# A change to a kernel

A Trainium2 kernel in raw Bass. Each change is traced through the code before it is run; then its result is given, and at the end why.

## The inputs

From the reference program:

~~~python
D_MODEL = 1024
BATCH = 1
SEQ = 512
DEPTH = 2
N_MIXERS = 2
N_CONV_LAYERS = (DEPTH + 1) // 2
N_ATTN_LAYERS = DEPTH // 2
CONV_WIDTH = 3
N_HEADS = 16
HEAD_DIM = D_MODEL // N_HEADS
GRID_W = 64
WIN_H_MAX = 8
WIN_W = 16
D_FF = 4 * D_MODEL
NORM_EPS = 1e-6
kernel_name = "hybrid_shortconv_natten2d_encoder"
_drawn_inputs = setup_inputs
def setup_inputs(seed: int = 0) -> dict:
    key = jax.random.key(seed)
    ks = jax.random.split(key, 16)
    d = D_MODEL
    f32 = jnp.float32
    nrm = lambda k, shp, s: jax.random.normal(k, shp, f32) * s
    return {
        "x": nrm(ks[0], (BATCH, SEQ, d), 1.0),
        "norm_mix": 1.0 + nrm(ks[1], (DEPTH, d), 0.05),
        "conv_w_in": nrm(ks[2], (N_CONV_LAYERS, d, 3 * d), d ** -0.5),
        "conv_w": nrm(ks[3], (N_CONV_LAYERS, CONV_WIDTH, d), CONV_WIDTH ** -0.5),
        "conv_w_out": nrm(ks[4], (N_CONV_LAYERS, d, d), d ** -0.5),
        "attn_w_qkv": nrm(ks[5], (N_ATTN_LAYERS, d, 3 * d), d ** -0.5),
        "attn_rpb": nrm(ks[6], (N_ATTN_LAYERS, N_HEADS, 2 * WIN_H_MAX - 1, 2 * WIN_W - 1), 0.5),
        "attn_w_o": nrm(ks[7], (N_ATTN_LAYERS, d, d), d ** -0.5),
        "norm_mlp": 1.0 + nrm(ks[8], (DEPTH, d), 0.05),
        "mlp_w_up": nrm(ks[9], (DEPTH, d, D_FF), d ** -0.5),
        "mlp_w_down": nrm(ks[10], (DEPTH, D_FF, d), D_FF ** -0.5),
        "norm_final": 1.0 + nrm(ks[11], (d,), 0.05),
    }
def setup_inputs(seed=0):
    import zlib
    import numpy as np
    out = dict(_drawn_inputs(seed))
    spreads = {}
    factors = {}
    for name, (base, spread) in spreads.items():
        noise = np.random.default_rng([zlib.crc32(name.encode()), seed]).standard_normal(out[name].shape)
        drawn = base * np.exp(spread * noise) if base else spread * noise
        out[name] = __import__('jax').numpy.asarray(drawn.astype(out[name].dtype))
    for name, factor in factors.items():
        out[name] = (out[name] * factor).astype(out[name].dtype)
    return out
~~~

## The kernel

This version passes the check below. Parts that the changes do not touch are left out, as marked.

~~~python
import concourse.bass as bass
from concourse import mybir
from contextlib import ExitStack
P = 128
D = 1024
SEQ = 512
KT = D // P
HEADS = 16
HD = D // HEADS
ROWS, GW, WIN = 8, 64, 16
CHUNKS = 4
EPS = 1e-6
W_CV = 0
W_B = 16
W_OUT = 24
W_MLP0 = 38
W_V = W_MLP0 + 22 * CHUNKS
W_QK = W_V + 8
W_WO = W_QK + 16
W_MLP1 = W_WO + 8
W_END = W_MLP1 + 22 * CHUNKS
SLOTS = 4
X_SLOTS = 4
NORMAL = ("P1", "P2", "P6", "P5", "P7", "P3", "P4")
LAST = ("P1", "P2", "P5", "P6", "P3", "P7", "P4")
N_SECOND = 1 + 2 * CHUNKS
ENDS = (0, CHUNKS, 2 * CHUNKS)
STARTS = (0, 1, CHUNKS + 1)
FIRST_BANK = {"P1": 0, "P6": 0, "P7": 0, "P4": 0, "P5": 2, "P3": 2, "P2": 4}
X_SLOT_OF = {"P1": 0, "P2": 1, "P6": 2, "P5": 3}
TARGET = {"P1": (0, 0), "P2": (0, 0), "P6": (0, 1), "P5": (1, 1), "P7": (1, 1), "P3": (0, 1), "P4": (1, 0)}
KEYS = [(0, 23), (8, 31), (24, 31), (40, 24)]
HALVES = [(0, 1), (2, 3)]
CHUNKS_OF = [[(ROWS * c0, P), (ROWS * c0 + P, ROWS * nk - P)] for c0, nk in KEYS]
PROB_W = max(2 * ROWS * (KEYS[a][1] + KEYS[b][1]) for a, b in HALVES)
BIAS_W = ROWS * (23 + 31 + 24)
MASKED = -1e30
def second_first(tc):
    if tc == 0:
        return W_OUT
    return W_MLP0 + 22 * (tc - 1) + 8 if tc <= CHUNKS else W_MLP1 + 22 * (tc - 1 - CHUNKS) + 8
def up_unit(n, c, m):
    return (W_MLP0 if n == 0 else W_MLP1) + 22 * c + m
# ... lines 44 to 55 left out
UNIT_OF_RING = [w for w in range(W_END) if ring_of(w) is not None]
def order_of(tc):
    return LAST if tc in ENDS else NORMAL
# ... lines 59 to 62 left out
ADDS_WO = 16 + 12 * CHUNKS + 4
def adds_after(tc, name):
    order = order_of(tc)
    done = order[:order.index(name) + 1]
    n = sum(2 for p in done if p != "P2" or tc in ENDS) + (2 if tc in ENDS and "P7" in done else 0)
    return adds_before(tc) + n
def first_bank(tc, name):
    return 2 if name == "P4" and tc in ENDS else FIRST_BANK[name]
def x_index(tc, pos):
    return X_SLOT_OF.get(order_of(tc)[pos], pos)
def product_end(tc, pos):
    return second_first(tc) + 2 * pos + 2
def encoder(nc, x, x_tok, wave, weights, blocks, small, gains, rpb, out):
    f32, f32r = mybir.dt.float32, mybir.dt.float32r
    ALU, ACT = mybir.AluOpType, mybir.ActivationFunctionType
    ctx = ExitStack()
    with ctx:
        def sb(name, shape, dt=f32):
            return ctx.enter_context(nc.sbuf_tensor(name, shape, dt))
        def sem(name):
            return ctx.enter_context(nc.semaphore(name))
        xs = sb("xs", [P, 4, D])
        a_h = sb("a_h", [P, KT, SEQ], f32r)
        a_l = sb("a_l", [P, KT, SEQ], f32r)
# ... lines 87 to 92 left out
        gb = sb("gb", [P, D])
# ... lines 94 to 97 left out
        nrm = sb("nrm", [P, 6, 4])
# ... lines 99 to 101 left out
        def stage(k):
            return raw_all[:, 4 * P * k:4 * P * (k + 1)].rearrange("p (s n) -> p s n", s=4)
        def first_form(t, w):
            return t[:, w % SLOTS, :].rearrange("p (k n) -> p k n", k=KT)
        def second_form(t, w):
            return t[:, w % SLOTS, :].rearrange("p (k n) -> p k n", k=2)
# ... lines 108 to 110 left out
        Y = [big[:, 6144 + 2048 * q:8192 + 2048 * q] for q in range(4)]
        T1, T2 = big[:, 14336:16384], big[:, 16384:18432]
        Y11, Y12, Y21, Y22 = Y
        Y_SOURCE = {"P1": Y11, "P2": Y21, "P6": T2, "P5": T1, "P7": Y12, "P3": Y22, "P4": Y21}
# ... lines 115 to 123 left out
        xn = [big[:, 4096:5120], big[:, 5120:6144], big[:, 0:1024], big[:, 1024:2048]]
        v_tile = [big[:, 6144 + D * t:6144 + D * (t + 1)] for t in range(4)]
        v_shift = [big[:, 10240 + D * s:10240 + D * (s + 1)] for s in range(4)]
        V_AT = [(v_tile[0], v_tile[1]), (v_shift[0], v_shift[1]), (v_shift[1], v_shift[2]),
# ... lines 128 to 132 left out
        BIAS_AT = [0, 8 * 23, 8 * 23, 8 * 54]
# ... lines 134 to 138 left out
        bank = [ctx.enter_context(nc.psum_tensor(f"bank{b}", [P, 512], f32)) for b in range(8)]
        score, tposed, attn_out = bank[2:4], bank[4:6], bank[6]
        sums, spread = bank[7][:, 0:4], bank[6]
        def norm_banks(n, half):
            if n == 3:
                return [(0, 1, 2, 7), (3, 4, 5, 6)][half]
            return [(4, 5, 6, 7), (2, 3, 0, 1)][half]
        WO_BANKS = [(0, 1, 7, 2), (3, 4, 5, 6)]
        V_BANKS = [(4, 5, 6, 7), (0, 1, 2, 3)]
        def q_bank(j):
            return 0 if j else 7
        def k_bank(j):
            return 1 if j else 6
        def up_bank(n, c, m):
            if c == 0 and m < 4:
                return norm_banks(2 * n + 1, 0)[m]
            return 6 + m % 2
# ... lines 156 to 162 left out
        rows_dram = nc.dram_tensor("bias_rows", [HEADS, ROWS, 31, ROWS], f32, kind="Internal").ap()
        bias_dram = nc.dram_tensor("bias_tiles", [P, HEADS, BIAS_W], f32, kind="Internal").ap()
# ... lines 165 to 169 left out
        gb_in = sem("gb_in")
# ... lines 171 to 182 left out
        sqa_zero = sem("sqa_zero")
# ... lines 184 to 189 left out
        unit_done = sem("unit_done")
        tile_done = sem("tile_done")
# ... lines 192 to 201 left out
        a_hi = sem("a_hi")
        a_ready = sem("a_ready")
# ... lines 204 to 208 left out
        x_lo = sem("x_lo")
        adds = sem("adds")
        sq_acc = sem("sq_acc")
        xn_ready = sem("xn_ready")
        tr_done = sem("tr_done")
        out_ready = sem("out_ready")
        v_got = sem("v_got")
        v_done = sem("v_done")
# ... lines 217 to 229 left out
        def gain(n, m):
            return par[:, n * KT + m:n * KT + m + 1]
# ... lines 232 to 241 left out
                     "P5": (t_sum, 3 * tc + 1), "P6": (t_sum, 3 * tc + 2), "P7": (t_sum, 3 * tc + 3),
                     "P4": (t4_in, 16 * (tc + 1))}[name]
            return Y_SOURCE[name][:, D * u:D * (u + 1)], *there
        def x_count(tc, pos):
            return {"P1": 4, "P2": 12, "P6": 15, "P5": 16}.get(order_of(tc)[pos], 13 + pos)
        def pos_of(tc, name):
            return order_of(tc).index(name)
        block = ctx.enter_context(nc.Block())
        @block.sync
        def _(sp):
            sp.dma_start(par[:], small).then_inc(par_in, 16)
            for k in range(KT):
                sp.dma_start(xT[:, k, :], x[k]).then_inc(x_in[k], 16)
                sp.dma_start(raw_all[:, 4 * P * k:4 * P * (k + 1)], wave[k]).then_inc(first_in[k], 16)
            for r in range(4, len(UNIT_OF_RING)):
                sp.wait_ge(w_split, UNIT_OF_RING[r - 4] + 1)
                sp.dma_start(raw_all[:, D * (r % 4):D * (r % 4 + 1)], weights[r]).then_inc(raw_in[r % 4], 16)
                if r == 8:
                    sp.wait_ge(ssq_added, KT - 1)
                    for t in range(4):
                        sp.dma_start(xs[:, t, :], x_tok[t]).then_inc(xs_in, 16)
            for t in range(3):
                sp.wait_ge(out_ready, t + 1)
                sp.dma_start(out[t], xn[t]).then_inc(stored, 16)
            for f in range(2):
                sp.wait_ge(out_ready, 4 + f)
                at = slice(512 * f, 512 * f + 512)
                sp.dma_start(out[3][:, at], xn[3][:, at]).then_inc(stored, 16)
            sp.wait_ge(stored, 16 * 5)
        @block.gpsimd
        def _(pool):
            def load_block(tc, q):
                pool.dma_start(Y[q], blocks[tc, q]).then_inc(y_in[q], 16)
            def load_gain(n):
                if n > 1:
                    pool.wait_ge(xn_ready, 4 * (n - 1))
                pool.dma_start(gb[:], gains[n - 1]).then_inc(gb_in, 16)
            def add_t4(tc):
                pool.wait_ge(t_sum, 3 * tc + 2)
                pool.wait_ge(w_split, second_first(tc) + 4)
                pool.dma_start(Y21, T2, accum_op=ALU.add).then_inc(t4_in, 16)
            def reload(tc):
                order = order_of(tc)
                for q, name in (((0, "P1"), (3, "P3"), (1, "P7"), (2, "P4")) if order is LAST else
                                ((0, "P1"), (1, "P7"), (3, "P3"), (2, "P4"))):
                    pool.wait_ge(w_split, product_end(tc, order.index(name)))
                    load_block(tc + 1, q)
# ... lines 289 to 306 left out
                               ).then_inc(masked_out, 16)
            for q in (0, 1, 3, 2):
                load_block(0, q)
            load_gain(1)
            pool.wait_ge(rows_in, 16 * ROWS)
            pool.wait_ge(masked_out, 16 * KT)
            for c in range(WIN):
                for blk in (0, 1, 3):
# ... lines 315 to 318 left out
                    src = rows_dram[:, :, first:first + WIN, :].rearrange("h r c k -> r h (c k)")
                    pool.dma_start(dst, src).then_inc(tiles_in, 16)
            add_t4(0)
            reload(0)
            load_gain(2)
            for tc in range(1, CHUNKS + 1):
                add_t4(tc)
                if tc < CHUNKS:
                    reload(tc)
            load_gain(3)
            pool.wait_ge(w_split, second_first(CHUNKS) + 14)
            pool.memset(v_shift[3][HD:P, :], 0.0).then_inc(shift_zero, 1)
            for half in range(2):
# ... lines 332 to 337 left out
            pool.wait_ge(tiles_in, 16 * 3 * WIN)
            pool.wait_ge(tr_done, 16)
            for j in range(KT):
                load_bias(j)
            pool.wait_ge(pv_done, 2 * KT)
            for q in (0, 1, 3, 2):
                load_block(CHUNKS + 1, q)
            load_gain(4)
            for tc in range(CHUNKS + 1, N_SECOND):
                add_t4(tc)
                if tc < N_SECOND - 1:
                    reload(tc)
        @block.tensor
        def _(pe):
            def three(dst, sh, sl, mh, ml, start, stop, again=False):
                nc.tensor.matmul(dst, sh, mh, start=start, stop=False, skip_group_check=again)
                nc.tensor.matmul(dst, sh, ml, start=False, stop=False, skip_group_check=again)
                return nc.tensor.matmul(dst, sl, mh, start=False, stop=stop, skip_group_check=again)
            def unit(w, b, half=None, ready=None):
                wh, wl = first_form(wh_all, w), first_form(wl_all, w)
                cols = slice(0, SEQ) if half is None else slice(256 * half, 256 * half + 256)
                pe.wait_ge(w_split, w + 1)
                for k in range(KT):
                    if ready is not None:
                        pe.wait_ge(a_ready, ready + k // 2 + 1)
                    last = three(bank[b][:, cols], wh[:, k, :], wl[:, k, :], a_h[:, k, cols], a_l[:, k, cols],
                                 k == 0, k == KT - 1, half is not None)
                if half != 0:
                    last.then_inc(unit_done, 1)
            def transposes(n, half):
                for t in range(2):
                    pe.wait_ge(xn_ready, 4 * (n - 1) + 2 * half + t + 1)
                    for k in range(KT):
                        b = norm_banks(n, half)[k // 2]
                        at = 256 * (k % 2) + P * t
                        last = nc.tensor.transpose(bank[b][:, at:at + P], xn[2 * half + t][:, P * k:P * k + P], ident[:])
                        if t and k % 2:
                            last.then_inc(tr_done, 1)
            def second(tc):
                order = order_of(tc)
                for pos, name in enumerate(order):
                    w = second_first(tc) + 2 * pos
                    b = first_bank(tc, name)
                    if name == "P1":
                        pe.wait_ge(adds, adds_before(tc))
                        if tc == 0:
                            pe.wait_ge(h_ready, 6)
                        else:
                            pe.wait_ge(relu_done, 8 * (tc - 1) + 6)
                    if name == "P5" and tc == 0:
                        pe.wait_ge(h_ready, 8)
                    if name == "P6":
                        pe.wait_ge(adds, adds_after(tc, "P1"))
                    if name == "P7":
                        pe.wait_ge(adds, adds_after(tc, "P6"))
                    if name == "P3":
                        pe.wait_ge(adds, adds_after(tc, "P5"))
                    if name == "P4":
                        pe.wait_ge(adds, adds_after(tc, "P3" if tc in ENDS else "P7"))
                    fresh = (name in ("P1", "P5") or (name == "P2" and tc in STARTS) or
                             (name == "P4" and tc in ENDS))
                    xh, xl = x_part(tc, pos, False), x_part(tc, pos, True)
                    def step(k, t):
                        wh, wl = second_form(wh_all, w + k // 2), second_form(wl_all, w + k // 2)
                        return three(bank[b + t][:], xh[:, k, P * t:P * t + P], xl[:, k, P * t:P * t + P],
                                     wh[:, k % 2, :], wl[:, k % 2, :], fresh and k == 0, k == 3, True)
                    if pos > 0:
                        pe.wait_ge(x_lo, 19 * tc + x_count(tc, pos))
                    if name == "P4" and tc in ENDS:
                        pe.wait_ge(w_split, w + 2)
                        for k in range(4):
                            last = step(k, 0)
                        last.then_inc(tile_done, 1)
                        if tc < N_SECOND - 1:
                            transposes(1 if tc == 0 else 2, 0)
                        for k in range(4):
                            last = step(k, 1)
                        last.then_inc(unit_done, 2)
                        continue
                    for k in range(4):
                        if k % 2 == 0:
                            pe.wait_ge(w_split, w + k // 2 + 1)
                        if pos == 0:
                            pe.wait_ge(x_lo, 19 * tc + k + 1)
                        for t in range(2):
                            last = step(k, t)
                        if k % 2:
                            last.then_inc(unit_done, 1)
            def mlp(n):
                norm = 2 * n + 1
                for c in range(CHUNKS):
                    if c == 0:
                        for m in range(3):
                            unit(up_unit(n, c, m), up_bank(n, c, m), 0, KT * norm)
                        transposes(norm, 1)
                        unit(up_unit(n, c, 3), up_bank(n, c, 3), 0, KT * norm)
                        for m in range(4):
                            unit(up_unit(n, c, m), up_bank(n, c, m), 1, KT * norm + 4)
                    for m in range(4 if c == 0 else 0, KT):
                        pe.wait_ge(relu_done, 32 * n + 8 * c + m - 1)
                        unit(up_unit(n, c, m), up_bank(n, c, m))
                    second(1 + CHUNKS * n + c)
            def values_unit(w, tiles, banks, ready):
                wh, wl = second_form(wh_all, w), second_form(wl_all, w)
                pe.wait_ge(w_split, w + 1)
                i = (w - W_V) % 4
                for j in range(2):
                    k = 2 * i + j
                    if ready is not None:
                        pe.wait_ge(a_ready, ready + max(i + 1, 2))
                    for t in tiles:
                        last = three(bank[banks[t]][:], a_h[:, k, P * t:P * t + P], a_l[:, k, P * t:P * t + P],
                                     wh[:, j, :], wl[:, j, :], k == 0, k == KT - 1)
                return last
# ... lines 452 to 533 left out
            second(0)
            mlp(0)
            for i in range(3):
                values_unit(W_V + i, (0, 1), V_BANKS[0], KT * 2)
            transposes(2, 1)
            values_unit(W_V + 3, (0, 1), V_BANKS[0], KT * 2).then_inc(v_done, 1)
            for i in range(4):
                values_unit(W_V + i, (2, 3), V_BANKS[0], KT * 2 + 4).then_inc(unit_done, 1)
            for i in range(4, 8):
                values_unit(W_V + i, range(4), V_BANKS[1], None).then_inc(unit_done, 1)
            pe.wait_ge(v_got, 4)
            unit(W_QK, q_bank(0))
# ... lines 546 to 599 left out
        def _(act):
            def hi(w):
                if w >= W_END:
                    return
                src, there, count = source(w)
                act.wait_ge(there, count)
                act.wait_ge(unit_done, w - 3)
                nc.scalar.activation(wh_all[:, w % SLOTS, :], src, ACT.Copy).then_inc(w_hi, 1)
# ... lines 608 to 612 left out
            def x_sums(tc, k):
                act.wait_ge(s_ready, 4 * tc + k + 1)
                if tc and k == 0:
                    act.wait_ge(unit_done, product_end(tc - 1, 6))
                nc.scalar.activation(x_part(tc, pos_of(tc, "P6"), False)[:, k, :], S2[:, k, :], ACT.Copy).then_inc(x_hi, 1)
                nc.scalar.activation(x_part(tc, pos_of(tc, "P5"), False)[:, k, :], S1[:, k, :], ACT.Copy).then_inc(x_hi, 1)
            def x_rest(tc, pos):
                src = {"P7": hraw[:, 0:4, 256:512], "P3": hraw[:, 4:8, 0:256], "P4": hraw[:, 4:8, 256:512]}[order_of(tc)[pos]]
                before = ("P1", "P2", "P6")[pos - 4]
                act.wait_ge(unit_done, product_end(tc, pos_of(tc, before)))
                nc.scalar.activation(x_part(tc, pos, False), src, ACT.Copy).then_inc(x_hi, 1)
            def squares(n, t, part):
                cols = slice(0, D) if part is None else slice(512 * part, 512 * part + 512)
                junk = xn[t][:, cols]
                nc.scalar.activation(junk, xs[:, t, cols], ACT.Square,
                                     accum_out=sqa[:, n - 1, part or 0, t:t + 1]).then_inc(sq_acc, 1)
            def root(n, half, at=None):
                act.wait_ge(var_ready, 1 + 2 * (n - 1) + half + 1)
                at = at or slice(2 * half, 2 * half + 2)
                nc.scalar.activation(nrm[:, 2, at], nrm[:, 1, at], ACT.Sqrt).then_inc(std_ready, 1)
            def a_round(n, half):
                for i in range(4):
                    act.wait_ge(tr_done, 8 * (n - 1) + 4 * half + i + 1)
                    nc.scalar.activation(a_h[:, 2 * i:2 * i + 2, 256 * half:256 * half + 256],
                                         bank[norm_banks(n, half)[i]][:].rearrange("p (k t) -> p k t", k=2),
                                         ACT.Copy).then_inc(a_hi, 1)
            def second(tc):
                first, order, n = second_first(tc), order_of(tc), {0: 1, CHUNKS: 2, 2 * CHUNKS: 4}.get(tc)
                for pos in range(7):
                    for u in range(2):
                        if n is not None and pos == 6:
                            continue
                        hi(first + 2 * pos + u + 4)
                        if (pos, u) == (0, 0):
                            x_sums(tc, 3)
                    if pos < 2:
                        x_rest(tc, pos + 4)
                    if pos == pos_of(tc, "P6"):
                        x_rest(tc, 6)
                    if n is not None and pos == 4:
                        act.wait_ge(sqa_zero, 1)
                        act.wait_ge(adds, adds_after(tc, "P3"))
                        squares(n, 0, None)
                        squares(n, 1, None)
                    if n is not None and pos == 5:
                        root(n, 0)
                        act.wait_ge(adds, adds_after(tc, "P7") - 2)
                        squares(n, 2, 1)
                        squares(n, 3, 1)
                if n is None:
                    return
                if n < 4:
                    a_round(n, 0)
                for t in range(2):
                    act.wait_ge(adds, adds_after(tc, "P7") + t + 1)
                    squares(n, 2 + t, 0)
                    if n == 4:
                        root(n, 1 + t, slice(2 + t, 3 + t))
                if n == 4:
                    return
                hi(first + 16)
                root(n, 1)
                hi(first + 17)
                a_round(n, 1)
            def mlp(n):
                for c in range(CHUNKS):
                    tc = 1 + CHUNKS * n + c
                    for m in range(KT):
                        w = up_unit(n, c, m)
                        act.wait_ge(unit_done, w + 1)
                        nc.scalar.activation(hraw[:, m, :], bank[up_bank(n, c, m)][:], ACT.Relu).then_inc(relu_done, 1)
                        hi(w + 4)
                        act.wait_ge(relu_done, 32 * n + 8 * c + m + 1)
                        nc.scalar.activation(hraw[:, m, :], hraw[:, m, :], ACT.Square).then_inc(h_ready, 1)
                        x_first(tc, m)
                        if m > 4:
                            x_sums(tc, m - 5)
                    second(tc)
# ... lines 691 to 751 left out
            for i in range(4):
                hi(W_WO + i + 4)
            act.wait_ge(adds, ADDS_WO + 6)
            squares(3, 0, None)
            squares(3, 1, None)
            root(3, 0)
            for i in range(4, 7):
                hi(W_WO + i + 4)
            a_round(3, 0)
            hi(W_WO + 11)
            act.wait_ge(adds, ADDS_WO + 8)
            squares(3, 2, None)
            squares(3, 3, None)
            root(3, 1)
            a_round(3, 1)
            mlp(1)
        @block.vector
        def _(dve):
            steps = [0]
            def link(instruction):
                steps[0] = steps[0] + 1
                instruction.then_inc(chain, 1)
                dve.wait_ge(chain, steps[0])
            def lo(w):
                if w >= W_END:
                    return
                s = w % SLOTS
                src, _, _ = source(w)
                dve.wait_ge(w_hi, w + 1)
                nc.vector.tensor_tensor(wl_all[:, s, :], src, wh_all[:, s, :].bitcast(f32), ALU.subtract).then_inc(w_split, 1)
# ... lines 782 to 788 left out
            def x_sums(tc, k):
                count = 7 + 3 * k if k < 3 else 15
                rest(tc, pos_of(tc, "P6"), slice(k, k + 1), S2[:, k:k + 1, :], count)
                rest(tc, pos_of(tc, "P5"), slice(k, k + 1), S1[:, k:k + 1, :], count + 1)
# ... lines 793 to 805 left out
            def x_rest(tc, pos):
                src = {"P7": hraw[:, 0:4, 256:512], "P3": hraw[:, 4:8, 0:256], "P4": hraw[:, 4:8, 256:512]}[order_of(tc)[pos]]
                if pos == 4:
                    dve.wait_ge(s_ready, 4 * tc + 4)
                rest(tc, pos, slice(0, 4), src, x_count(tc, pos))
# ... lines 811 to 822 left out
            def add(index, t, f, b):
                if index > 1:
                    dve.wait_ge(adds, index - 1)
                cols = slice(512 * f, 512 * f + 512)
                nc.vector.tensor_tensor(xs[:, t, cols], bank[b][:], xs[:, t, cols], ALU.add).then_inc(adds, 1)
            def evict(tc, pos):
                name = order_of(tc)[pos]
                if name == "P2" and tc not in ENDS:
                    return
                dve.wait_ge(unit_done, product_end(tc, pos))
                half, f = TARGET[name]
                both = name == "P7" and tc in ENDS
                for t in range(2):
                    add(adds_after(tc, name) - (4 if both else 2) + t, 2 * half + t, f, FIRST_BANK[name] + t)
                if both:
                    for t in range(2):
                        add(adds_after(tc, name) - 2 + t, 2 + t, 0, FIRST_BANK[name] + t)
            SQ_PER = (6, 6, 4, 6)
            def inverse_rms(n, half, at=None):
                before = sum(SQ_PER[:n - 1])
                if at is not None:
                    dve.wait_ge(sq_acc, before + 4 + half)
                elif SQ_PER[n - 1] == 4:
                    dve.wait_ge(sq_acc, before + 2 * half + 2)
                else:
                    dve.wait_ge(sq_acc, before + (2 if half == 0 else 6))
                at = at or slice(2 * half, 2 * half + 2)
                link(nc.vector.tensor_tensor(nrm[:, 0, at], sqa[:, n - 1, 0, at], sqa[:, n - 1, 1, at], ALU.add))
                nc.vector.tensor_scalar(nrm[:, 1, at], nrm[:, 0, at], 1.0 / D, EPS, ALU.mult, ALU.add).then_inc(var_ready, 1)
                dve.wait_ge(std_ready, 1 + 2 * (n - 1) + half + 1)
                link(nc.vector.reciprocal(nrm[:, 3, at], nrm[:, 2, at]))
                link(nc.vector.tensor_tensor(nrm[:, 4, at], nrm[:, 3, at], nrm[:, 3, at], ALU.mult))
                link(nc.vector.scalar_tensor_tensor(out=nrm[:, 4, at], in0=nrm[:, 4, at], scalar=-0.5, in1=nrm[:, 1, at],
                                                    op0=ALU.mult, op1=ALU.mult))
                link(nc.vector.scalar_tensor_tensor(out=nrm[:, 5, at], in0=nrm[:, 4, at], scalar=1.5, in1=nrm[:, 3, at],
                                                    op0=ALU.add, op1=ALU.mult))
            def normalised(n, t, signal):
                dve.wait_ge(gb_in, 16 * n)
                nc.vector.scalar_tensor_tensor(out=xn[t], in0=xs[:, t, :], scalar=nrm[:, 5, t:t + 1], in1=gb[:],
                                               op0=ALU.mult, op1=ALU.mult).then_inc(signal, 1)
            def a_rest(n, half):
                for i in range(4):
                    dve.wait_ge(a_hi, KT * n + 4 * half + i + 1)
                    at = slice(256 * half, 256 * half + 256)
                    nc.vector.tensor_tensor(a_l[:, 2 * i:2 * i + 2, at],
                                            bank[norm_banks(n, half)[i]][:].rearrange("p (k t) -> p k t", k=2),
                                            a_h[:, 2 * i:2 * i + 2, at].bitcast(f32), ALU.subtract).then_inc(a_ready, 1)
            def second(tc):
                first, order, n = second_first(tc), order_of(tc), {0: 1, CHUNKS: 2, 2 * CHUNKS: 4}.get(tc)
                signal = out_ready if n == 4 else xn_ready
                for pos in range(7):
                    for u in range(2):
                        if n is not None and pos == 6:
                            continue
                        if u == 1:
                            evict(tc, pos)
                        lo(first + 2 * pos + u + 3)
                        if (pos, u) == (0, 0):
                            x_sums(tc, 3)
                        if (pos, u) == (5, 0) and n is not None:
                            inverse_rms(n, 0)
                            normalised(n, 0, signal)
                            normalised(n, 1, signal)
                    if 1 <= pos < 3:
                        x_rest(tc, pos + 3)
                    if pos == pos_of(tc, "P6") + 1:
                        x_rest(tc, 6)
                if n is None:
                    return
                at = adds_after(tc, "P7")
                lo(first + 15)
                dve.wait_ge(tile_done, 1 if tc == 0 else 2 if tc == CHUNKS else 4)
                add(at, 2, 0, 2)
                if n == 4:
                    inverse_rms(n, 1, slice(2, 3))
                    normalised(n, 2, signal)
                    dve.wait_ge(unit_done, first + 14)
                    add(at + 1, 3, 0, 3)
                    inverse_rms(n, 2, slice(3, 4))
                    for f in (slice(0, 512), slice(512, D)):
                        nc.vector.scalar_tensor_tensor(out=xn[3][:, f], in0=xs[:, 3, f], scalar=nrm[:, 5, 3:4],
                                                       in1=gb[:, f], op0=ALU.mult, op1=ALU.mult).then_inc(signal, 1)
                    return
                a_rest(n, 0)
                dve.wait_ge(unit_done, first + 14)
                add(at + 1, 3, 0, 3)
                lo(first + 16)
                inverse_rms(n, 1)
                normalised(n, 2, signal)
                normalised(n, 3, signal)
                lo(first + 17)
                a_rest(n, 1)
            def mlp(n):
                for c in range(CHUNKS):
                    tc = 1 + CHUNKS * n + c
                    for m in range(KT):
                        w = up_unit(n, c, m)
                        dve.wait_ge(unit_done, w + 1)
                        if c or m:
                            lo(w + 3)
                        if 0 < m < 4:
                            sums_of_y(tc, m - 1)
                        if m < 4:
                            x_first(tc, m)
                        else:
                            sums_of_x(tc, m)
                        if m > 4:
                            x_sums(tc, m - 5)
                    second(tc)
# ... lines 932 to 1079 left out
            for i in range(4):
                lo(W_WO + i + 4)
            dve.wait_ge(unit_done, W_WO + 4)
            for t in range(4):
                add(ADDS_WO + t, t, 0, WO_BANKS[0][t])
            dve.wait_ge(tile_done, 3)
            for t in range(2):
                add(ADDS_WO + 4 + t, t, 1, WO_BANKS[1][t])
            inverse_rms(3, 0)
            normalised(3, 0, xn_ready)
            normalised(3, 1, xn_ready)
            for i in range(4, 7):
                lo(W_WO + i + 4)
            a_rest(3, 0)
            dve.wait_ge(unit_done, W_WO + 8)
            for t in range(2, 4):
                add(ADDS_WO + 4 + t, t, 1, WO_BANKS[1][t])
            lo(W_WO + 11)
            inverse_rms(3, 1)
            normalised(3, 2, xn_ready)
            normalised(3, 3, xn_ready)
            a_rest(3, 1)
            mlp(1)
def kernel(x, norm_mix, conv_w_in, conv_w, conv_w_out, attn_w_qkv, attn_rpb, attn_w_o, norm_mlp,
           mlp_w_up, mlp_w_down, norm_final):
    import numpy as np
    import concourse.bacc as bacc
    from concourse.bass_utils import run_bass_kernel_spmd
    def units(w, rows, cols):
        block = w[P * KT * rows:P * KT * (rows + 1), P * cols:P * (cols + 1)]
        return block.reshape(KT, P, P).transpose(1, 0, 2).reshape(P, KT * P)
    def wide(w, rows, cols):
        block = w[2 * P * rows:2 * P * (rows + 1), 512 * cols:512 * (cols + 1)]
        return block.reshape(2, P, 512).transpose(1, 0, 2).reshape(P, 1024)
    def quarters(w):
        return [np.concatenate([wide(w, 2 * a, b), wide(w, 2 * a + 1, b)], axis=1) for a in range(2) for b in range(2)]
    w_in, w_qkv = conv_w_in[0], attn_w_qkv[0]
    order = []
    for m in range(KT):
        order += [units(w_in, 0, KT + m), units(w_in, 0, 2 * KT + m)]
    order += [units(w_in, 0, m) for m in range(KT)]
    order += [units(mlp_w_up[0], 0, m) for m in range(CHUNKS * KT)]
    w_v = w_qkv[:, 2 * D:]
    order += [wide(w_v, i, b) for b in range(2) for i in range(4)]
    for j in range(KT):
        order += [units(w_qkv, 0, j), units(w_qkv, 0, KT + j)]
    order += [wide(attn_w_o[0], i, b) for b in range(2) for i in range(4)]
    order += [units(mlp_w_up[1], 0, m) for m in range(CHUNKS * KT)]
    weights = np.stack(order)
    wave = np.stack(order[:4]).reshape(4, P, KT, P).transpose(2, 1, 0, 3).reshape(KT, P, 4 * P)
    seconds = [conv_w_out[0]] + [mlp_w_down[n][D * c:D * (c + 1)] for n in range(2) for c in range(CHUNKS)]
    blocks = np.stack([np.stack(quarters(w)) for w in seconds])
    x_tok = x[0].reshape(ROWS, GW, D).transpose(1, 0, 2).reshape(4, P, D)
    x_t = x[0].reshape(ROWS, GW, D).transpose(2, 1, 0).reshape(KT, P, SEQ)
    vectors = [norm_mix[0], norm_mlp[0], norm_mix[1], norm_mlp[1], norm_final, *conv_w[0]]
    small = np.stack(vectors).reshape(8, KT, P).transpose(2, 0, 1).reshape(P, 8 * KT)
    gains = np.stack([np.broadcast_to(v, (P, D)) for v in vectors[1:5]])
    arrays = {"x": x_t, "x_tok": x_tok, "wave": wave, "weights": weights, "blocks": blocks, "small": small,
              "gains": gains, "rpb": attn_rpb[0].transpose(0, 2, 1)}
    arrays = {name: np.ascontiguousarray(a) for name, a in arrays.items()}
    nc = bacc.Bacc("TRN2", target_bir_lowering=False, num_devices=1)
    args = [nc.dram_tensor(name, a.shape, mybir.dt.from_np(a.dtype), kind="ExternalInput").ap()
            for name, a in arrays.items()]
    out = nc.dram_tensor("out", (4, P, D), mybir.dt.float32, kind="ExternalOutput").ap()
    encoder(nc, *args, out)
    got = run_bass_kernel_spmd(nc, [arrays], core_ids=[0]).results[0]["out"]
    return np.ascontiguousarray(got.reshape(GW, ROWS, D).transpose(1, 0, 2).reshape(1, SEQ, D))
~~~

## The check

Each version is built for the chip and then run in the instruction-level simulator with its race detector on. The run must end, and the outputs must be finite and agree with the reference within bounds. A version can fail by a data race, a semaphore race, a deadlock, NaN or inf, wrong values, a read of memory that it has not written, or a refusal by the build. The simulator fills memory that was never written with NaN and refuses most reads of bytes that still belong to an earlier tile. The race detector takes semaphore waits and drains, with what follows from them, as order. Queue order serves between TensorE's matmuls and transposes, except in the row-tile case below; on another engine it does not order a compute instruction's write after an earlier compute instruction's read, whatever the distance. It also counts as data races, when nothing orders them, two engines on one PSUM bank and 32-partition quadrant, reads included; two matmuls from different row tiles of one tiling mode into one bank and quadrant; and two Pool instructions in which different Q7 cores both read or both write the same 16 partitions, the cores being counted from each operand's start partition. A wait on an engine's compute instruction covers its earlier compute instructions. Most reads of SBUF or PSUM bytes last written under another tensor's name are refused, padding included.

## Change 1, to the kernel above

~~~diff
--- before.py
+++ after.py
@@ -209,7 +209,9 @@
         x_lo = sem("x_lo")
         adds = sem("adds")
         sq_acc = sem("sq_acc")
-        xn_ready = sem("xn_ready")
+        rms_ready = sem("rms_ready")
+        xn_even = sem("xn_even")
+        xn_odd = sem("xn_odd")
         tr_done = sem("tr_done")
         out_ready = sem("out_ready")
         v_got = sem("v_got")
@@ -242,6 +244,8 @@
                      "P5": (t_sum, 3 * tc + 1), "P6": (t_sum, 3 * tc + 2), "P7": (t_sum, 3 * tc + 3),
                      "P4": (t4_in, 16 * (tc + 1))}[name]
             return Y_SOURCE[name][:, D * u:D * (u + 1)], *there
+        def a_place(n, half):
+            return KT + 2 * KT * (n - 1) + KT * half
         def x_count(tc, pos):
             return {"P1": 4, "P2": 12, "P6": 15, "P5": 16}.get(order_of(tc)[pos], 13 + pos)
         def pos_of(tc, name):
@@ -272,10 +276,6 @@
         def _(pool):
             def load_block(tc, q):
                 pool.dma_start(Y[q], blocks[tc, q]).then_inc(y_in[q], 16)
-            def load_gain(n):
-                if n > 1:
-                    pool.wait_ge(xn_ready, 4 * (n - 1))
-                pool.dma_start(gb[:], gains[n - 1]).then_inc(gb_in, 16)
             def add_t4(tc):
                 pool.wait_ge(t_sum, 3 * tc + 2)
                 pool.wait_ge(w_split, second_first(tc) + 4)
@@ -307,7 +307,7 @@
                                ).then_inc(masked_out, 16)
             for q in (0, 1, 3, 2):
                 load_block(0, q)
-            load_gain(1)
+            pool.dma_start(gb[:], gains).then_inc(gb_in, 16)
             pool.wait_ge(rows_in, 16 * ROWS)
             pool.wait_ge(masked_out, 16 * KT)
             for c in range(WIN):
@@ -320,12 +320,10 @@
                     pool.dma_start(dst, src).then_inc(tiles_in, 16)
             add_t4(0)
             reload(0)
-            load_gain(2)
             for tc in range(1, CHUNKS + 1):
                 add_t4(tc)
                 if tc < CHUNKS:
                     reload(tc)
-            load_gain(3)
             pool.wait_ge(w_split, second_first(CHUNKS) + 14)
             pool.memset(v_shift[3][HD:P, :], 0.0).then_inc(shift_zero, 1)
             for half in range(2):
@@ -342,7 +340,6 @@
             pool.wait_ge(pv_done, 2 * KT)
             for q in (0, 1, 3, 2):
                 load_block(CHUNKS + 1, q)
-            load_gain(4)
             for tc in range(CHUNKS + 1, N_SECOND):
                 add_t4(tc)
                 if tc < N_SECOND - 1:
@@ -359,14 +356,14 @@
                 pe.wait_ge(w_split, w + 1)
                 for k in range(KT):
                     if ready is not None:
-                        pe.wait_ge(a_ready, ready + k // 2 + 1)
+                        pe.wait_ge(a_ready, ready + max(k + 1, 2))
                     last = three(bank[b][:, cols], wh[:, k, :], wl[:, k, :], a_h[:, k, cols], a_l[:, k, cols],
                                  k == 0, k == KT - 1, half is not None)
                 if half != 0:
                     last.then_inc(unit_done, 1)
             def transposes(n, half):
                 for t in range(2):
-                    pe.wait_ge(xn_ready, 4 * (n - 1) + 2 * half + t + 1)
+                    pe.wait_ge(xn_odd if t else xn_even, 2 * (n - 1) + half + 1)
                     for k in range(KT):
                         b = norm_banks(n, half)[k // 2]
                         at = 256 * (k % 2) + P * t
@@ -428,11 +425,11 @@
                 for c in range(CHUNKS):
                     if c == 0:
                         for m in range(3):
-                            unit(up_unit(n, c, m), up_bank(n, c, m), 0, KT * norm)
+                            unit(up_unit(n, c, m), up_bank(n, c, m), 0, a_place(norm, 0))
                         transposes(norm, 1)
-                        unit(up_unit(n, c, 3), up_bank(n, c, 3), 0, KT * norm)
+                        unit(up_unit(n, c, 3), up_bank(n, c, 3), 0, a_place(norm, 0))
                         for m in range(4):
-                            unit(up_unit(n, c, m), up_bank(n, c, m), 1, KT * norm + 4)
+                            unit(up_unit(n, c, m), up_bank(n, c, m), 1, a_place(norm, 1))
                     for m in range(4 if c == 0 else 0, KT):
                         pe.wait_ge(relu_done, 32 * n + 8 * c + m - 1)
                         unit(up_unit(n, c, m), up_bank(n, c, m))
@@ -444,7 +441,7 @@
                 for j in range(2):
                     k = 2 * i + j
                     if ready is not None:
-                        pe.wait_ge(a_ready, ready + max(i + 1, 2))
+                        pe.wait_ge(a_ready, ready + max(k + 1, 4))
                     for t in tiles:
                         last = three(bank[banks[t]][:], a_h[:, k, P * t:P * t + P], a_l[:, k, P * t:P * t + P],
                                      wh[:, j, :], wl[:, j, :], k == 0, k == KT - 1)
@@ -534,11 +531,11 @@
             second(0)
             mlp(0)
             for i in range(3):
-                values_unit(W_V + i, (0, 1), V_BANKS[0], KT * 2)
+                values_unit(W_V + i, (0, 1), V_BANKS[0], a_place(2, 0))
             transposes(2, 1)
-            values_unit(W_V + 3, (0, 1), V_BANKS[0], KT * 2).then_inc(v_done, 1)
+            values_unit(W_V + 3, (0, 1), V_BANKS[0], a_place(2, 0)).then_inc(v_done, 1)
             for i in range(4):
-                values_unit(W_V + i, (2, 3), V_BANKS[0], KT * 2 + 4).then_inc(unit_done, 1)
+                values_unit(W_V + i, (2, 3), V_BANKS[0], a_place(2, 1)).then_inc(unit_done, 1)
             for i in range(4, 8):
                 values_unit(W_V + i, range(4), V_BANKS[1], None).then_inc(unit_done, 1)
             pe.wait_ge(v_got, 4)
@@ -630,18 +627,19 @@
                 act.wait_ge(var_ready, 1 + 2 * (n - 1) + half + 1)
                 at = at or slice(2 * half, 2 * half + 2)
                 nc.scalar.activation(nrm[:, 2, at], nrm[:, 1, at], ACT.Sqrt).then_inc(std_ready, 1)
+            def normalised(n, t):
+                act.wait_ge(rms_ready, 2 * (n - 1) + t // 2 + 1)
+                nc.scalar.activation(xn[t], xs[:, t, :], ACT.Copy, scale=nrm[:, 5, t:t + 1]).then_inc(xn_even, 1)
             def a_round(n, half):
-                for i in range(4):
-                    act.wait_ge(tr_done, 8 * (n - 1) + 4 * half + i + 1)
-                    nc.scalar.activation(a_h[:, 2 * i:2 * i + 2, 256 * half:256 * half + 256],
-                                         bank[norm_banks(n, half)[i]][:].rearrange("p (k t) -> p k t", k=2),
-                                         ACT.Copy).then_inc(a_hi, 1)
+                at = slice(256 * half, 256 * half + 256)
+                for k in range(KT):
+                    act.wait_ge(tr_done, 8 * (n - 1) + 4 * half + k // 2 + 1)
+                    src = bank[norm_banks(n, half)[k // 2]][:, 256 * (k % 2):256 * (k % 2) + 256]
+                    nc.scalar.activation(a_h[:, k, at], src, ACT.Copy, scale=gain(n, k)).then_inc(a_hi, 1)
             def second(tc):
-                first, order, n = second_first(tc), order_of(tc), {0: 1, CHUNKS: 2, 2 * CHUNKS: 4}.get(tc)
-                for pos in range(7):
+                first, n = second_first(tc), {0: 1, CHUNKS: 2, 2 * CHUNKS: 4}.get(tc)
+                for pos in range(7 if n is None else 5):
                     for u in range(2):
-                        if n is not None and pos == 6:
-                            continue
                         hi(first + 2 * pos + u + 4)
                         if (pos, u) == (0, 0):
                             x_sums(tc, 3)
@@ -649,20 +647,23 @@
                         x_rest(tc, pos + 4)
                     if pos == pos_of(tc, "P6"):
                         x_rest(tc, 6)
-                    if n is not None and pos == 4:
-                        act.wait_ge(sqa_zero, 1)
-                        act.wait_ge(adds, adds_after(tc, "P3"))
-                        squares(n, 0, None)
-                        squares(n, 1, None)
-                    if n is not None and pos == 5:
-                        root(n, 0)
-                        act.wait_ge(adds, adds_after(tc, "P7") - 2)
-                        squares(n, 2, 1)
-                        squares(n, 3, 1)
                 if n is None:
                     return
+                act.wait_ge(sqa_zero, 1)
+                act.wait_ge(adds, adds_after(tc, "P3"))
+                squares(n, 0, None)
+                squares(n, 1, None)
+                root(n, 0)
+                hi(first + 14)
+                if n < 4:
+                    normalised(n, 0)
+                hi(first + 15)
                 if n < 4:
                     a_round(n, 0)
+                act.wait_ge(adds, adds_after(tc, "P7") - 2)
+                squares(n, 2, 1)
+                squares(n, 3, 1)
+                hi(first + 16)
                 for t in range(2):
                     act.wait_ge(adds, adds_after(tc, "P7") + t + 1)
                     squares(n, 2 + t, 0)
@@ -670,9 +671,9 @@
                         root(n, 1 + t, slice(2 + t, 3 + t))
                 if n == 4:
                     return
-                hi(first + 16)
                 root(n, 1)
                 hi(first + 17)
+                normalised(n, 2)
                 a_round(n, 1)
             def mlp(n):
                 for c in range(CHUNKS):
@@ -755,14 +756,17 @@
             squares(3, 0, None)
             squares(3, 1, None)
             root(3, 0)
-            for i in range(4, 7):
-                hi(W_WO + i + 4)
+            normalised(3, 0)
+            hi(W_WO + 8)
+            hi(W_WO + 9)
             a_round(3, 0)
+            hi(W_WO + 10)
             hi(W_WO + 11)
             act.wait_ge(adds, ADDS_WO + 8)
             squares(3, 2, None)
             squares(3, 3, None)
             root(3, 1)
+            normalised(3, 2)
             a_round(3, 1)
             mlp(1)
         @block.vector
@@ -838,7 +842,7 @@
                     for t in range(2):
                         add(adds_after(tc, name) - 2 + t, 2 + t, 0, FIRST_BANK[name] + t)
             SQ_PER = (6, 6, 4, 6)
-            def inverse_rms(n, half, at=None):
+            def variance(n, half, at=None):
                 before = sum(SQ_PER[:n - 1])
                 if at is not None:
                     dve.wait_ge(sq_acc, before + 4 + half)
@@ -849,40 +853,39 @@
                 at = at or slice(2 * half, 2 * half + 2)
                 link(nc.vector.tensor_tensor(nrm[:, 0, at], sqa[:, n - 1, 0, at], sqa[:, n - 1, 1, at], ALU.add))
                 nc.vector.tensor_scalar(nrm[:, 1, at], nrm[:, 0, at], 1.0 / D, EPS, ALU.mult, ALU.add).then_inc(var_ready, 1)
+            def inverse_rms(n, half, at=None):
+                at = at or slice(2 * half, 2 * half + 2)
                 dve.wait_ge(std_ready, 1 + 2 * (n - 1) + half + 1)
                 link(nc.vector.reciprocal(nrm[:, 3, at], nrm[:, 2, at]))
                 link(nc.vector.tensor_tensor(nrm[:, 4, at], nrm[:, 3, at], nrm[:, 3, at], ALU.mult))
                 link(nc.vector.scalar_tensor_tensor(out=nrm[:, 4, at], in0=nrm[:, 4, at], scalar=-0.5, in1=nrm[:, 1, at],
                                                     op0=ALU.mult, op1=ALU.mult))
-                link(nc.vector.scalar_tensor_tensor(out=nrm[:, 5, at], in0=nrm[:, 4, at], scalar=1.5, in1=nrm[:, 3, at],
-                                                    op0=ALU.add, op1=ALU.mult))
-            def normalised(n, t, signal):
-                dve.wait_ge(gb_in, 16 * n)
-                nc.vector.scalar_tensor_tensor(out=xn[t], in0=xs[:, t, :], scalar=nrm[:, 5, t:t + 1], in1=gb[:],
-                                               op0=ALU.mult, op1=ALU.mult).then_inc(signal, 1)
+                nc.vector.scalar_tensor_tensor(out=nrm[:, 5, at], in0=nrm[:, 4, at], scalar=1.5, in1=nrm[:, 3, at],
+                                               op0=ALU.add, op1=ALU.mult).then_inc(rms_ready, 1)
+                dve.wait_ge(rms_ready, 2 * (n - 1) + half + 1)
+            def normalised(n, t):
+                nc.vector.tensor_scalar(xn[t], xs[:, t, :], nrm[:, 5, t:t + 1], None, ALU.mult).then_inc(xn_odd, 1)
+            def result(t, f=slice(0, D)):
+                dve.wait_ge(gb_in, 16)
+                nc.vector.scalar_tensor_tensor(out=xn[t][:, f], in0=xs[:, t, f], scalar=nrm[:, 5, t:t + 1], in1=gb[:, f],
+                                               op0=ALU.mult, op1=ALU.mult).then_inc(out_ready, 1)
             def a_rest(n, half):
-                for i in range(4):
-                    dve.wait_ge(a_hi, KT * n + 4 * half + i + 1)
-                    at = slice(256 * half, 256 * half + 256)
-                    nc.vector.tensor_tensor(a_l[:, 2 * i:2 * i + 2, at],
-                                            bank[norm_banks(n, half)[i]][:].rearrange("p (k t) -> p k t", k=2),
-                                            a_h[:, 2 * i:2 * i + 2, at].bitcast(f32), ALU.subtract).then_inc(a_ready, 1)
+                at = slice(256 * half, 256 * half + 256)
+                for k in range(KT):
+                    dve.wait_ge(a_hi, a_place(n, half) + k + 1)
+                    src = bank[norm_banks(n, half)[k // 2]][:, 256 * (k % 2):256 * (k % 2) + 256]
+                    nc.vector.scalar_tensor_tensor(out=a_l[:, k, at], in0=src, scalar=gain(n, k),
+                                                   in1=a_h[:, k, at].bitcast(f32), op0=ALU.mult,
+                                                   op1=ALU.subtract).then_inc(a_ready, 1)
             def second(tc):
-                first, order, n = second_first(tc), order_of(tc), {0: 1, CHUNKS: 2, 2 * CHUNKS: 4}.get(tc)
-                signal = out_ready if n == 4 else xn_ready
-                for pos in range(7):
+                first, n = second_first(tc), {0: 1, CHUNKS: 2, 2 * CHUNKS: 4}.get(tc)
+                for pos in range(7 if n is None else 5):
                     for u in range(2):
-                        if n is not None and pos == 6:
-                            continue
                         if u == 1:
                             evict(tc, pos)
                         lo(first + 2 * pos + u + 3)
                         if (pos, u) == (0, 0):
                             x_sums(tc, 3)
-                        if (pos, u) == (5, 0) and n is not None:
-                            inverse_rms(n, 0)
-                            normalised(n, 0, signal)
-                            normalised(n, 1, signal)
                     if 1 <= pos < 3:
                         x_rest(tc, pos + 3)
                     if pos == pos_of(tc, "P6") + 1:
@@ -890,26 +893,38 @@
                 if n is None:
                     return
                 at = adds_after(tc, "P7")
-                lo(first + 15)
-                dve.wait_ge(tile_done, 1 if tc == 0 else 2 if tc == CHUNKS else 4)
-                add(at, 2, 0, 2)
+                variance(n, 0)
+                lo(first + 13)
+                inverse_rms(n, 0)
                 if n == 4:
+                    result(0)
+                    result(1)
+                    evict(tc, 5)
+                    dve.wait_ge(tile_done, 4)
+                    add(at, 2, 0, 2)
+                    variance(n, 1, slice(2, 3))
                     inverse_rms(n, 1, slice(2, 3))
-                    normalised(n, 2, signal)
+                    result(2)
                     dve.wait_ge(unit_done, first + 14)
                     add(at + 1, 3, 0, 3)
+                    variance(n, 2, slice(3, 4))
                     inverse_rms(n, 2, slice(3, 4))
-                    for f in (slice(0, 512), slice(512, D)):
-                        nc.vector.scalar_tensor_tensor(out=xn[3][:, f], in0=xs[:, 3, f], scalar=nrm[:, 5, 3:4],
-                                                       in1=gb[:, f], op0=ALU.mult, op1=ALU.mult).then_inc(signal, 1)
+                    result(3, slice(0, 512))
+                    result(3, slice(512, D))
                     return
+                normalised(n, 1)
+                lo(first + 14)
+                evict(tc, 5)
                 a_rest(n, 0)
+                lo(first + 15)
+                dve.wait_ge(tile_done, n)
+                add(at, 2, 0, 2)
                 dve.wait_ge(unit_done, first + 14)
                 add(at + 1, 3, 0, 3)
                 lo(first + 16)
+                variance(n, 1)
                 inverse_rms(n, 1)
-                normalised(n, 2, signal)
-                normalised(n, 3, signal)
+                normalised(n, 3)
                 lo(first + 17)
                 a_rest(n, 1)
             def mlp(n):
@@ -1085,19 +1100,20 @@
             dve.wait_ge(tile_done, 3)
             for t in range(2):
                 add(ADDS_WO + 4 + t, t, 1, WO_BANKS[1][t])
+            variance(3, 0)
             inverse_rms(3, 0)
-            normalised(3, 0, xn_ready)
-            normalised(3, 1, xn_ready)
-            for i in range(4, 7):
-                lo(W_WO + i + 4)
+            normalised(3, 1)
+            lo(W_WO + 8)
+            lo(W_WO + 9)
             a_rest(3, 0)
+            lo(W_WO + 10)
             dve.wait_ge(unit_done, W_WO + 8)
             for t in range(2, 4):
                 add(ADDS_WO + 4 + t, t, 1, WO_BANKS[1][t])
             lo(W_WO + 11)
+            variance(3, 1)
             inverse_rms(3, 1)
-            normalised(3, 2, xn_ready)
-            normalised(3, 3, xn_ready)
+            normalised(3, 3)
             a_rest(3, 1)
             mlp(1)
 def kernel(x, norm_mix, conv_w_in, conv_w, conv_w_out, attn_w_qkv, attn_rpb, attn_w_o, norm_mlp,
@@ -1133,7 +1149,7 @@
     x_t = x[0].reshape(ROWS, GW, D).transpose(2, 1, 0).reshape(KT, P, SEQ)
     vectors = [norm_mix[0], norm_mlp[0], norm_mix[1], norm_mlp[1], norm_final, *conv_w[0]]
     small = np.stack(vectors).reshape(8, KT, P).transpose(2, 0, 1).reshape(P, 8 * KT)
-    gains = np.stack([np.broadcast_to(v, (P, D)) for v in vectors[1:5]])
+    gains = np.broadcast_to(norm_final, (P, D))
     arrays = {"x": x_t, "x_tok": x_tok, "wave": wave, "weights": weights, "blocks": blocks, "small": small,
               "gains": gains, "rpb": attn_rpb[0].transpose(0, 2, 1)}
     arrays = {name: np.ascontiguousarray(a) for name, a in arrays.items()}
~~~

### Trace

1. The diff in order, without judgement.
 - Semaphores: `xn_ready` becomes `rms_ready`, `xn_even`, `xn_odd`.
 - `a_place(n, half)` is new: 8 + 16(n-1) + 8·half, for `a_hi` and `a_ready`.
 - Pool: `load_gain` and its waits go; one DMA fills `gb`, `gb_in` reaches 16.
 - PE `unit`: wait becomes `ready + max(k + 1, 2)`. `transposes`: waits on `xn_even` or `xn_odd`. `values_unit`: `max(k + 1, 4)`. Call sites use `a_place`.
 - ACT: new `normalised` writes `xn[0]`, `xn[2]`; `a_round` runs 8 trips over 256-column half banks with `scale=gain(n, k)`; `second` is re-ordered for end chunks.
 - ACT, section after the output projection: `hi` calls moved, `normalised(3, ·)` added.
 - DVE: `inverse_rms` split into `variance` and `inverse_rms`; `normalised` writes odd tiles; `result` writes the output; `a_rest` runs 8 half-bank trips; `second` is re-ordered.
 - DVE, section after the projection: the same re-ordering.
 - Host: `gains` becomes a [128, 1024] array of `norm_final`.

2. Does the gain still reach the right place? The old `gains` were `vectors[1:5]`, so n = 1, 2, 3 meant norm_mlp[0], norm_mix[1], norm_mlp[1]. `gain(n, m)` takes `par` column n·8 + m, and `small` stacks the same `vectors`; n = 1 gives norm_mlp[0]. After the transpose, partitions are features, so a [P, 1] scalar per k is the right shape. The final norm keeps `gb`, now norm_final. `gb` is written once, so dropping the `xn_ready` waits before its reloads exposes no overwrite. Values agree.

3. Semaphore counts. The first norm contributes 8 to `a_hi` and `a_ready`, as the old constant `KT * n` at n = 1 showed. Then n = 1 adds 16: `a_place(1,0)` = 8, `(1,1)` = 16, `(2,0)` = 24, `(3,0)` = 40, `(3,1)` = 48. These match eight increments per half. `xn_even` and `xn_odd` each get one increment per half: 1, 2 for n = 1 and 5, 6 for n = 3. `rms_ready` reaches 2 per norm, and 7, 8, 9 for n = 4. Each of these semaphores has a single incrementing engine. The counts hold.

4. Could the re-ordering in `second(0)` lock up? Here first = 24 and the order is P1, P2, P5, P6, P3, P7, P4.
 - The ACT loop ends with `hi(first + 13)`; the DVE loop ends with `lo(first + 12)` and the eviction of P3.
 - ACT squares tiles 0 and 1, `variance(1, 0)` waits for `sq_acc` 2, and `root` waits for `var_ready`. DVE then runs `lo(first + 13)`, whose `hi` is already issued, and `inverse_rms`.
 - `hi(first + 14)` needs `unit_done` first + 11, given by the first half of P7. P7 needs `w_split` first + 12, available from `lo(first + 11)`.
 - P4 waits for `w_split` first + 14, given by `lo(first + 13)`. PE then waits in `transposes` for `xn_even` 1 and `xn_odd` 1; neither producer needs P4's second tile first.
 - `hi(first + 16)` needs `unit_done` first + 13, reached when P4 adds 2. That needs only the first-half transposes, and ACT has already issued `a_round(1, 0)`.
 - For the second half, `variance(1, 1)` needs `sq_acc` 6: two, two and two squares are issued first.
 No cycle appears in these lines.

5. New writes to `xn`. ACT `squares` leaves junk in `xn[0]` and `xn[1]`. `variance` waits on `sq_acc` before `inverse_rms`, so DVE's write of `xn[1]` follows the ACT write. ACT's own write of `xn[0]` waits on `rms_ready`, which comes later than that `sq_acc` wait. `xn[2]` and `xn[3]` follow in the same way from `sq_acc` 6. `nrm[:, 5, ...]` is read by ACT only after the increment on its writer. These accesses are ordered.

6. New operands. ACT takes a per-partition scale pointer, which the ScalarE page of the Trainium skill allows. In `a_rest` the vector instruction has one PSUM tensor (`src`), one SBUF tensor and an SBUF scalar, all starting at partition 0, so there is neither a second PSUM input nor a quadrant mismatch. No rule is broken here. The direct `par_in` wait on each engine is in left-out lines.

7. PE against the readers of the half banks. For n = 1, `norm_banks(1, 0)` is (4, 5, 6, 7). `unit` for m = 0 writes bank 4 after `a_ready` is at least 8 + 2, meaning both halves of bank 4 were consumed by DVE, and by ACT before it. Bank 5 follows the whole first unit, whose last wait is 8 + 8. In `values_unit`, tiles 0 and 1 write banks 4 and 5 and wait for 24 + 4, which releases both. These minimums protect PE's writes.

8. ACT against DVE on those banks. Formerly one trip of `a_round` read a whole bank and then raised `a_hi`, so DVE entered bank i only after ACT had left it. Now `a_round(1, 0)` issues:
 - k = 0: wait `tr_done` ≥ 1, read bank 4 columns 0:256, `a_hi` becomes 9;
 - k = 1: wait `tr_done` ≥ 8·0 + 0 + 1 = 1 again, read bank 4 columns 256:512, `a_hi` becomes 10.
 DVE's `a_rest(1, 0)` does `dve.wait_ge(a_hi, a_place(n, half) + k + 1)`: for k = 0 that is 9, and it then reads bank 4 columns 0:256. Is anything placing ACT's k = 1 read before or after that DVE read?

9. Search for such an order. ACT's k = 1 waits only on `tr_done`, which PE raises and which was already met for k = 0; it waits on nothing from DVE. DVE's k = 0 wait of 9 is met by k = 0 alone. The DVE work just before is `lo(first + 14)` and `evict(tc, 5)`, which depend on `hi(first + 14)` and P7, both ahead of `a_round`. `lo(first + 15)` comes after `a_rest`, and its `hi` is also ahead of `a_round`. So no wait orders the pair. Both engines touch bank 4, all four quadrants; the columns differ, but the check counts a bank and quadrant, reads included. The Trainium skill's PSUM page says that ScalarE-read with VectorE-read on one bank and quadrant collides even on disjoint columns.

10. Other trips. A middle one, k = 4: DVE waits for 13 and reads bank 6's low half while ACT's k = 5 reads its high half. The last pair is bank 7: DVE k = 6 waits for 15 and ACT k = 7 is free to run. Odd k closes, since waiting for k + 1 covers both halves of the bank. Thus every even k is exposed, in both halves of all three norms. With DVE idle at the wait, `a_hi` = 9 releases it exactly as ACT proceeds to k = 1, so overlap is also the likely timing.

11. Weighing. Gains, counts, progress and the `xn` overlays hold in the printed lines. The fault that remains is the unordered pair of reads of bank 4 in the first `a_round`/`a_rest`, a PSUM bank conflict present on every schedule in the sense of order. It should be reported as a data race in the first MLP norm, before any output exists.

Verdict before the run: it fails with a data race (chance of passing: 4 in 100).

### Result

The version failed with a data race.

~~~text
PsumBankConflict: PSUM bank conflict (core 0): DVE READ(bank4) and the earlier Activation READ(bank4) both use PSUM bank 4, partitions 0-31, and nothing orders them: the earlier instruction is Activation instruction #88 and engine DVE is only synchronized with Activation instructions through #87.
Prior Instruction I-6592 : ACT Activation wait:S[tr_done]>=1 out=[dt.float32r@a_h_set+512:[[4096, 128], [1, 256]]] in=[dt.float32@bank4_set+256:[[512, 128], [1, 256]], 0, dt.float32@par_set+9:[[64, 128], [1, 1]], 0] func=ActivationFunctionType.Copy  update:S[a_hi]++1
Current Instruction I-8488 : DVE TensorScalarPtr wait:S[a_hi]>=9 out=[dt.float32r@a_l_set:[[4096, 128], [1, 256]]] in=[dt.float32@bank4_set:[[512, 128], [1, 256]], dt.float32@par_set+8:[[64, 128], [1, 1]], dt.float32@a_h_set:[[4096, 128], [1, 256]]] op0=AluOpType.mult reverse0=False op1=AluOpType.subtract reverse1=False apply_transpose=False is_tensor_scalar_addr=False is_scalar_tensor_tensor=True is_tensor_tensor_scan=False negate_second_output=False  update:S[a_ready]++1
~~~

## Trying a fix

Steps 8 to 10 found it. I-8488 waits for `a_hi` 9, counting Activation #87; I-6592, #88, raises 10 while reading bank 4 columns 256:512. Every even `k` of `a_rest` must wait for both `a_round` trips on its bank.

~~~diff
--- before.py
+++ after.py
@@ -873,5 +873,5 @@
                 at = slice(256 * half, 256 * half + 256)
                 for k in range(KT):
-                    dve.wait_ge(a_hi, a_place(n, half) + k + 1)
+                    dve.wait_ge(a_hi, a_place(n, half) + 2 * (k // 2) + 2)
                     src = bank[norm_banks(n, half)[k // 2]][:, 256 * (k % 2):256 * (k % 2) + 256]
                     nc.vector.scalar_tensor_tensor(out=a_l[:, k, at], in0=src, scalar=gain(n, k),
~~~

For `k` 0 and 1 the wait becomes 10, and the pairs after it wait for 12, 14 and 16, so DVE enters each bank after both ACT reads. The last count equals the eight increments that `a_round` makes, and ACT's odd trip needs only a `tr_done` count already met, so no cycle arises. All three norms share the line. What remains is a second fault that the first one hid, perhaps in the re-ordered end chunks or over a left-out `par_in` wait. Chance of passing: 87 in 100.

The patched version passed the check.

The run confirms that the new count orders both reads and that the first fault hid no second one that the check sees; the patched version was not run on a chip. It cures the fault with no more order than the bank needs, giving up only DVE's overlap with ACT inside one bank. "The last count equals the eight increments" is inexact: 16 is `a_place(1, 0)` = 8 plus eight. The "must" of the try is too strong: a wait of `a_round`'s odd trip for DVE's even trip on the same bank would order the pair too.

## Why change 1 failed

The deciding rule stands in the check and in the Trainium skill's PSUM page: two engines on one PSUM bank and 32-partition quadrant must be ordered, reads included.

Before the change, one ACT instruction read the whole bank before its single `a_hi` increment, so DVE came in after ACT had left.

A chip would be exposed too: the page reports measured ScalarE-read against VectorE-read collisions, disjoint columns included, with an error and mostly wrong data for the readers.

The trace in hindsight. The forecast was right, by the right cause. Steps 8 and 9 decided it. Step 10's extension to every even `k` recounts correctly (13 for `k` = 4, 15 for `k` = 6) and fits a repair that changes all even trips; the failing run itself names only the first pair. The pass of the patched version bears out, for the simulator, the conclusions of steps 3 to 5 and 7 on counts, progress, `xn` overlays and PE bank reuse. Step 4 is wrong on where the DVE loop ends: its last call is `x_rest(0, 6)`, after the eviction of P3 and `lo(first + 12)`, and the helper `rest` that it calls is in left-out lines. In step 5, the total of 6 squares is that of n = 1; `SQ_PER` gives n = 3 only 4. Step 6 left the `par_in` wait to unseen lines, and the pass shows no fault there.

To carry over. When a PSUM access is split into several instructions and another engine follows it by a per-piece semaphore count, check that every piece is ordered against each of the follower's accesses to the same bank and 32-partition quadrant, by a count that covers the piece or by a wait the other way, since disjoint columns and read against read still conflict.
